# A change to a kernel

A Trainium2 kernel in raw Bass. Each change is traced through the code before it is run; then its result is given, and at the end why.

## The inputs

From the reference program:

~~~python
D_MODEL = 1024
BATCH = 1
SEQ = 1024
DEPTH = 1
DEC_BATCH = 1
DEC_SEQ = 32
PAST_LEN = 256
CHUNK = 64
GLA_HEADS = 4
GLA_DK = 128
GLA_DV = 128
GLA_RANK = 16
GLA_TAU = 16.0
SWA_HEADS = 8
SWA_KV_HEADS = 2
SWA_GROUP = SWA_HEADS // SWA_KV_HEADS
SWA_HD = 64
WINDOW = 128
SWA_BAND = WINDOW // CHUNK
ROPE_DIM = SWA_HD // 4
ROPE_THETA = 500000.0
MEM_TOKENS = 256
MEM_HEADS = 4
MEM_HD = 128
D_FF = 2816
CONV_W = 3
N_BRANCH = 3
ALPHA = (2 * DEPTH) ** 0.25
BETA = (8 * DEPTH) ** -0.25
LN_EPS = 1e-5
IN_SIZES = (GLA_HEADS * GLA_DK, GLA_HEADS * GLA_DK, GLA_HEADS * GLA_DV, GLA_HEADS * GLA_DV, GLA_RANK,
            SWA_HEADS * SWA_HD, SWA_KV_HEADS * SWA_HD, SWA_KV_HEADS * SWA_HD,
            MEM_HEADS * MEM_HD, N_BRANCH * D_MODEL)
IN_COLS = sum(IN_SIZES)
SPLIT_AT = tuple(int(c) for c in np.cumsum(IN_SIZES)[:-1])
kernel_name = "hybrid_gla_swa_mem_convffn_step"
_drawn_inputs = setup_inputs
def setup_inputs(seed: int = 0) -> dict:
    key = jax.random.key(seed)
    ks = iter(jax.random.split(key, 32))
    def nrm(shape, scale):
        return jax.random.normal(next(ks), shape, jnp.float32) * scale
    L, D, F = DEPTH, D_MODEL, D_FF
    return {
        "x_prompt": nrm((BATCH, SEQ, D), 1.0),
        "x_sample": nrm((DEC_BATCH, DEC_SEQ, D), 1.0),
        "cache_swa_k": nrm((L, DEC_BATCH, WINDOW, SWA_KV_HEADS, SWA_HD), 1.0),
        "cache_swa_v": nrm((L, DEC_BATCH, WINDOW, SWA_KV_HEADS, SWA_HD), 1.0),
        "state_gla": nrm((L, DEC_BATCH, GLA_HEADS, GLA_DK, GLA_DV), 1.0),
        "cache_mem_k": nrm((L, DEC_BATCH, MEM_TOKENS, MEM_HEADS, MEM_HD), 1.0),
        "cache_mem_v": nrm((L, DEC_BATCH, MEM_TOKENS, MEM_HEADS, MEM_HD), 1.0),
        "cache_ffn_conv": nrm((L, DEC_BATCH, CONV_W - 1, 2 * F), 1.0),
        "mem_prompt": nrm((BATCH, MEM_TOKENS, D), 1.0),
        "ln1_g": 1.0 + nrm((L, D), 0.02),
        "ln1_b": nrm((L, D), 0.02),
        "ln2_g": 1.0 + nrm((L, D), 0.02),
        "ln2_b": nrm((L, D), 0.02),
        "w_in": nrm((L, D, IN_COLS), D ** -0.5),
        "b_gate": nrm((L, N_BRANCH * D), 0.02),
        "w_gla_a2": nrm((L, GLA_RANK, GLA_HEADS * GLA_DK), GLA_RANK ** -0.5),
        "b_gla_a": nrm((L, GLA_HEADS * GLA_DK), 0.1),
        "gla_norm_g": 1.0 + nrm((L, GLA_DV), 0.02),
        "swa_sinks": nrm((L, SWA_HEADS), 0.5),
        "w_mem_kv": nrm((L, D, 2 * MEM_HEADS * MEM_HD), D ** -0.5),
        "w_br_gla": nrm((L, GLA_HEADS * GLA_DV, D), (GLA_HEADS * GLA_DV) ** -0.5),
        "w_br_swa": nrm((L, SWA_HEADS * SWA_HD, D), (SWA_HEADS * SWA_HD) ** -0.5),
        "w_br_mem": nrm((L, MEM_HEADS * MEM_HD, D), (MEM_HEADS * MEM_HD) ** -0.5),
        "w_o": nrm((L, D, D), D ** -0.5 * BETA),
        "w_up": nrm((L, D, 2 * F), D ** -0.5),
        "conv_w": nrm((L, CONV_W, 2 * F), CONV_W ** -0.5),
        "conv_b": nrm((L, 2 * F), 0.02),
        "w_down": nrm((L, F, D), F ** -0.5 * BETA),
    }
def setup_inputs(seed=0):
    import zlib
    import numpy as np
    out = dict(_drawn_inputs(seed))
    spreads = {}
    factors = {'ln1_g': 2.713,
     'ln1_b': 2.78,
     'ln2_g': 22.515,
     'ln2_b': 23.098,
     'b_gate': 8.0,
     'gla_norm_g': 24.195,
     'swa_sinks': 200.0,
     'conv_b': 6.538,
     'cache_mem_k': 3.519,
     'w_br_swa': 8.0}
    for name, (base, spread) in spreads.items():
        noise = np.random.default_rng([zlib.crc32(name.encode()), seed]).standard_normal(out[name].shape)
        drawn = base * np.exp(spread * noise) if base else spread * noise
        out[name] = __import__('jax').numpy.asarray(drawn.astype(out[name].dtype))
    for name, factor in factors.items():
        out[name] = (out[name] * factor).astype(out[name].dtype)
    return out
~~~

## The kernel

This version passes the check below. Parts that the changes do not touch are left out, as marked.

~~~python
from contextlib import ExitStack
import numpy as np
import concourse.bass as bass
from concourse import mybir
F32 = mybir.dt.float32
F32R = mybir.dt.float32r
I32 = mybir.dt.int32
ALU = mybir.AluOpType
ACT = mybir.ActivationFunctionType
AX_X = mybir.AxisListType.X
P = 128
D = 1024
KD = D // P
# ... lines 14 to 16 left out
TT = SAMPLE + DEC
GROUPS = ((0, 352), (352, 352), (704, TT - 704))
GW = GROUPS[2][1]
NT = SEQ // P
TF = TT + 2
DG = ((0, 384), (384, 384), (768, TF - 768))
DW = 384
BASE, HALF = (0, 512), (256, 274)
NA = 7
ORDER = (0, 1, 2, 3, 5, 4, 6)
FIRST_ORDER = (0, 1, 3, 2, 4, 5, 6)
TILES = (0, 1, 2, 3, 4, 5, 8, 6, 7)
# ... lines 29 to 35 left out
ROPE_DIM, ROPE_THETA, SWA_HD = 16, 500000.0, 64
# ... lines 37 to 51 left out
T_WO = 70
# ... lines 53 to 55 left out
def shape_constants():
    ident = np.eye(P, dtype=np.float32)
# ... lines 58 to 64 left out
    half = ROPE_DIM // 2
# ... lines 66 to 92 left out
class Semaphores:
    def __init__(self, sem):
        self.w_split_hi, self.w_split_lo = map(sem, ("w_split_hi", "w_split_lo"))
# ... lines 96 to 99 left out
        self.rows_turned, self.x_hi_done, self.x_lo_done = map(sem, ("rows_turned", "x_hi_done", "x_lo_done"))
# ... lines 101 to 123 left out
        self.k_out_ready, self.sample_turned = map(sem, ("k_out_ready", "sample_turned"))
        self.sample_ready, self.v_out_ready = map(sem, ("sample_ready", "v_out_ready"))
        self.y_scaled, self.y_shifted = map(sem, ("y_scaled", "y_shifted"))
        self.oh_split, self.ol_split, self.y_mm, self.part_done = map(sem, ("oh_split", "ol_split", "y_mm", "part_done"))
        self.acc_add, self.acc_ready, self.mix_hi_done = map(sem, ("acc_add", "acc_ready", "mix_hi_done"))
        self.mix_ready, self.gate_sig = map(sem, ("mix_ready", "gate_sig"))
        self.out_mm, self.out_free, self.r_done = map(sem, ("out_mm", "out_free", "r_done"))
        self.a_hi_done, self.a_lo_done = map(sem, ("a_hi_done", "a_lo_done"))
        self.stats_done, self.aggr_done, self.sd_done = map(sem, ("stats_done", "aggr_done", "sd_done"))
        self.rs_done, self.scaled = map(sem, ("rs_done", "scaled"))
        self.shifted, self.x1_turned, self.x1_acc_done = map(sem, ("shifted", "x1_turned", "x1_acc_done"))
        self.x_summed, self.a_summed, self.kept = map(sem, ("x_summed", "a_summed", "kept"))
        self.prod_mm = [sem(f"prod_mm{i}") for i in range(2)]
        self.snapped = [sem(f"snapped{i}") for i in range(2)]
        self.combined = [sem(f"combined{i}") for i in range(2)]
# ... lines 139 to 145 stand in the diff
        program(nc, I, O, ctx)
def program(nc, I, O, ctx):
    sem = lambda name: ctx.enter_context(nc.semaphore(name))
    X_BYTES, Z_BYTES, B_BYTES, RING_BYTES = 2 * KD * TT * 4, 16 * TT * 4, 12 * TT * 4, 6 * 4096
    X_AT = align(nc.sbuf_base)
    Z_AT = X_AT + X_BYTES
    B_AT = Z_AT + Z_BYTES
# ... lines 153 to 155 left out
    act_hi = at("act_hi", [P, KD, TT], F32R, offset=X_AT)
    act_lo = at("act_lo", [P, KD, TT], F32R, offset=X_AT + KD * TT * 4)
# ... lines 158 to 167 left out
    ident = small.take("ident", [P, P], F32)
# ... lines 169 to 260 left out
    wo_hi, wo_lo = wo[:, :, 0], wo[:, :, 1]
    WO_RING = (4, 5)
    WO_ORDER = (6, 7, 0, 1, 4, 5, 2, 3)
    WO_USE = (0, 1, 4, 5, 2, 3, 6, 7)
# ... lines 265 to 273 left out
    ln_st = [n.take(f"ln_st{i}", [P, 2, 6], F32) for i in range(2)]
    ln_mv = [n.take(f"ln_mv{i}", [P, 2], F32) for i in range(2)]
# ... lines 276 to 316 left out
    fm = [at(f"fm{i}", [P, KD, DW], F32, offset=B_AT + KD * DW * 4 * i) for i in range(2)]
    y_late = [at(f"y_late{i}", [P, D], F32, offset=X_AT + KD * TT * 4 + 4096 * i) for i in range(6)]
    y_rows = [rows[0], rows[1], rows[0]] + y_late
    psum = ctx.enter_context(nc.psum_tensor("banks", [P, 8, 512], F32))
    bank = lambda b: psum[:, b, :]
# ... lines 322 to 349 left out
    def tok(t):
        return (SAMPLE, DEC) if isinstance(t, int) and t == NT else (t * P, P)
    def rope_ready(c):
        return PS_ATT + 3 * ATT_CHUNKS.index(c) + 3
# ... lines 354 to 360 stand in the diff
    X_ORDER = tuple((0, j) for j in (0, 1, 2, 6, 3, 4, 5)) + tuple((1, j) for j in range(NA))
    X0, H0 = 9, 9 + len(X_ORDER)
    D0 = T_FFN
    W0 = T_WO // 2 + 1
    KEPT = 16 * 9
    def wo_at(t):
        return TT - P if t == NT else t * P
    def mix_bank(p):
        return 4 - 2 * (p % 2)
    def x1_block(s, kh, ch):
        w = HALF[s]
        return x1f[s][:, 4 * kh:4 * kh + 4, ch * w:ch * w + w]
# ... lines 373 to 379 stand in the diff
        return 32 * (W0 + 1) if isinstance(c, int) and c < 2 else c * 16 + 32 * (W0 + 1)
    def wait_raw(engine, c, par):
        if par:
            engine.wait_ge(raw_b_landed, raw_count(c, par))
        else:
            for half in range(2):
                engine.wait_ge(w_landed[half], raw_count(c, par))
# ... lines 387 to 392 left out
    def passes(q_):
        g, rest = divmod(q_, 22)
        mh, k2 = divmod(rest, 11)
        return g, mh, k2
    def h_of(q_):
        if q_ < 22:
            return (q_,) + (q_ // 11, q_ % 11)
        if 33 <= q_ < 44:
            return (q_ - 11, 2, q_ - 33)
        return None
    @block.sync
    def _(sp):
        def load(turn, slot, halves):
            if not (isinstance(turn, int) and turn == 0):
                sp.wait_ge(q.w_split_lo, tile_of(turn, slot) - 1)
# ... lines 408 to 416 left out
        sp.dma_start(ident[:, :], I["c_ident"]).then_inc(q.consts, 16)
# ... lines 418 to 438 left out
        for half in range(2):
            sp.dma_start(wa2[RANK * half:RANK * (half + 1), :], I["w_gla_a2"][0]).then_inc(q.gla_consts, 16)
# ... lines 441 to 458 left out
        last = gate_loop(T_GATE_A // 2, 0, 8, gate_st, PS_GATE_A)
# ... lines 460 to 485 left out
        last = gate_loop(T_GATE_B // 2, 16, 4, gate_st2, PS_GATE_B)
# ... lines 487 to 540 left out
        def raw_pair(c, par):
            for half in range(2):
                for i in range(2):
                    sp.dma_start(raw4(par, half, i),
                                 w_up[:, 4 * i:4 * i + 4, bass.ds(c * P + half * DFF, P)]).then_inc(raw_b_landed if par else w_landed[half], 16)
        sp.wait_ge(q.w_split_lo, T_FFN)
# ... lines 547 to 576 left out
        def down(q_):
            g, mh, k2 = passes(q_)
            dst = w_raw[q_ % 2][:, :, :].rearrange("p (s k) c -> p s (k c)", s=2)
            if q_ >= 2:
                sp.wait_ge(q.w_split_lo, D0 + q_ - 1)
            for s in range(2):
                sp.dma_start(dst[:, s, :], w_down[:, 2 * k2 + s, 512 * mh:512 * mh + 512]).then_inc(w_landed[q_ % 2], 16)
        def load_h(n_, g, k2):
# ... lines 585 to 587 left out
            if g == 0:
                sp.wait_ge(q.kept, KEPT + 16 * (2 * k2 + 2))
            sp.dma_start(h_raw[n_ % 2][:, :, 0:w], h_keep[:, 2 * k2:2 * k2 + 2, c:c + w]).then_inc(h_landed[n_ % 2], 16)
        def load_x1(g, mm):
            c, w = DG[g]
            sp.dma_start(fm[g % 2][:, mm, 0:w], x1_keep[:, mm, c:c + w]).then_inc(x1_back, 16)
        sp.wait_ge(q.a_lo_done, a_count(LAST - 1, 6))
# ... lines 595 to 604 left out
        for q_ in range(4, ND):
# ... lines 606 to 613 left out
            if q_ == 40:
                sp.wait_ge(q.rows_turned, 9 + 3)
# ... lines 616 to 620 left out
            if q_ == 9:
                sp.wait_ge(q.prod_mm[1], NF * NA)
# ... lines 623 to 628 left out
        for t in range(6, 9):
            if t in LN2_POOL:
                sp.wait_ge(q.y_shifted, LN2_POOL.index(t) + 1)
            else:
                sp.wait_ge(q.shifted, 9 + sum(x not in LN2_POOL for x in range(t + 1)))
            if t < NT:
                sp.dma_start(O["y_prompt"][0, t * P:(t + 1) * P, :], y_rows[t][:, :]).then_inc(y_stored, 16)
            else:
                sp.dma_start(O["y_sample"][0], y_rows[t][0:DEC, :]).then_inc(y_stored, 16)
        sp.wait_ge(y_stored, 16 * 4)
# ... lines 639 to 661 stand in the diff
        for k in range(15):
            c = ROPE_CHUNKS[k // 3]
            g0, w = GROUPS[k % 3]
            pool.wait_ge(q.rope_mm, k + 1)
            pool.tensor_tensor(z[:, c, g0:g0 + w], z[:, c, g0:g0 + w], cos[:, g0:g0 + w], ALU.mult).then_inc(q.rope_cos, 1)
        def att_stage(t, b):
            c, w = tok(t)
# ... lines 669 to 706 left out
        pool.wait_ge(q.k_out_ready, 1)
        pool.dma_start(O["p_swa_k"][0, 0].rearrange("t h d -> t (h d)"), k_out[:, :]).then_inc(q.stored, 16)
        pool.dma_start(O["s_swa_k"][0, 0, P - DEC:P].rearrange("t h d -> t (h d)"), k_out_s[:, :]).then_inc(q.stored, 16)
        def a_sums12(c, par, sums=a_sum):
            a11, a21, a22 = raw4(par, 0, 0), raw4(par, 1, 0), raw4(par, 1, 1)
            wait_raw(pool, c, par)
            if not (isinstance(c, int) and c == 0):
                pool.wait_ge(q.a_lo_done, c * NA - 1)
            pool.tensor_tensor(sums[0], a21, a22, ALU.add).then_inc(q.a_summed, 1)
            if isinstance(c, int) and c == 0:
                pool.wait_ge(q.out_mm, 9)
# ... lines 718 to 752 left out
        pool.wait_ge(q.tails_ready, 2)
# ... lines 754 to 768 left out
    def _(pe):
# ... lines 770 to 825 left out
        def gla_tile(t, w, s_in, s_out, fill):
# ... lines 827 to 863 left out
            for h in range(H):
                pe.matmul(bank4(6)[:, h, 0:w], v_tok[0:w, h, :], att[0:w, h, 0:w], start=(h == 0), stop=False,
                          skip_group_check=True)
# ... lines 867 to 928 left out
        for n_ in range(2, 10):
# ... lines 930 to 997 left out
        def sample_keys():
# ... lines 999 to 1005 left out
            pe.transpose(bank(7)[:, P:2 * P], k_hist[:, :], ident[:, :]).then_inc(q.sample_turned, 1)
# ... lines 1007 to 1053 left out
        pe.transpose(bank(4)[0:DEC, P:2 * P], ks_s[:, P:P + DEC], ident[:, :]).then_inc(q.k_turned, 1)
        def merge_tile(turn, slot, k, y0, first):
# ... lines 1056 to 1058 left out
            for j in range(2):
                for gi, (c, w) in enumerate(GROUPS):
# ... lines 1061 to 1065 left out
                    if not (isinstance(y0, int) and y0 + y < 4):
                        pe.wait_ge(q.part_done, y0 + (y - 3))
# ... lines 1068 to 1075 left out
            for k in range(6):
                merge_tile(i * 3 + (T_MERGE // 2 + k // 2), k % 2, k, i * 36, False)
        def rows_turn(t, b, src, c0):
            c, w = tok(t)
# ... lines 1080 to 1101 stand in the diff
            pe.wait_ge(q.x1_acc_done, p)
# ... lines 1103 to 1117 stand in the diff
            if j == 1 and not (isinstance(c, int) and c == 0):
                pe.wait_ge(q.combined[s], c * 3)
            if j == 2:
                pe.wait_ge(q.snapped[s], c * 4 + 1)
            if j == 4:
                pe.wait_ge(q.snapped[s], c * 4 + 3)
            if j == 6:
                pe.wait_ge(q.combined[s], c * 3 + 2)
            b = bank_b(s) if j in (1, 5) else bank_c(s) if j == 3 else bank_a(par, s)
            fresh = j in (0, 1, 3)
            out = bank(b)[:, 0:w]
            for k in range(4):
                for n_, (a, x) in enumerate(((a_hi, xs_hi), (a_hi, xs_lo), (a_lo, xs_hi))):
                    last = pe.matmul(out, a[j][:, k, :], x[s][j][:, k, :], start=fresh and k == 0 and n_ == 0,
                                     stop=k == 3 and n_ == 2, skip_group_check=True)
            last.then_inc(q.prod_mm[s], 1)
        for j in range(5):
            block_product(0, 0, 0, j, True)
        x1(8)
        block_product(0, 0, 0, 5, True)
# ... lines 1138 to 1148 stand in the diff
        def r2(t):
            g = t // 3
            pe.wait_ge(q.out_free, 8 * (g + 1))
# ... lines 1152 to 1157 stand in the diff
            for s in range(2):
                last = pe.transpose(bank(0)[0:88, s * P:(s + 1) * P], tails[:, 2 * s:2 * s + 2, :].rearrange("p r j -> p (r j)"),
                                    ident[:, :])
            last.then_inc(q.tails_turned, 1)
        for q_ in range(ND):
            g, mh, k2 = passes(q_)
            c, w = DG[g]
            slot = q_ % 2
            wh, wl = (x[slot][:, :, :].rearrange("p (s k) c -> p s (k c)", s=2) for x in (w_hi, w_lo))
            pe.wait_ge(q.w_split_lo, D0 + q_ + 1)
            if h_of(q_):
                pe.wait_ge(q.x_lo_done, H0 + h_of(q_)[0] + 1)
            if k2 == 0:
# ... lines 1171 to 1176 left out
                if q_ == 22:
                    pe.wait_ge(q.tails_ready, 2)
                if q_ == 44:
                    pe.wait_ge(q.x_lo_done, H0 + 33)
                if g:
                    pe.wait_ge(q.out_free, 4 * (2 * g - 1 + mh))
                if g and mh:
                    pe.wait_ge(q.scaled, 9 + 3 * g)
            for mm in range(4):
                for s in range(2):
                    k = 2 * k2 + s
                    last = product(bank(4 * mh + mm)[:, 0:w], wh[:, s, mm * P:(mm + 1) * P], wl[:, s, mm * P:(mm + 1) * P],
                                   h_hi[g % 2][:, k, 0:w], h_lo[g % 2][:, k, 0:w], k == 0, k == NF - 1)
                if k2 == 10 and mm < 3:
                    last.then_inc(q.out_mm, 1)
# ... lines 1192 to 1201 stand in the diff
            if used is not None:
                act.wait_ge(*used)
            act.wait_ge(w_landed[slot], (turn + 1) * 32)
            dst = w_hi[slot] if dst is None else dst
            act.activation(dst[:, :, :], w_raw[slot][:, :, :], ACT.Copy).then_inc(q.w_split_hi, 1)
        for t in range(9):
            c, w = tok(t)
            act.wait_ge(q.rows_turned, t + 1)
            act.activation(act_hi[:, :, c:c + w], pair8(2 + 2 * (t % 2))[:, :, 0:w], ACT.Copy).then_inc(q.x_hi_done, 1)
# ... lines 1211 to 1213 left out
        act.activation(prm[:, :], bank(6)[:, 0:NPRM], ACT.Copy).then_inc(q.prm_ready, 1)
# ... lines 1215 to 1229 left out
        for gi, (c, w) in enumerate(GROUPS):
            s = PS_GA + gi
            act.wait_ge(q.proj_done, s + 1)
            act.activation(ga_T[0:2 * RANK, c:c + w], bank(gi % 2)[0:2 * RANK, 0:w], ACT.Copy).then_inc(q.proj_free, 1)
        def gate_out(s, par, gi, staging, stored):
# ... lines 1235 to 1238 left out
            act.activation(staging[gi][:, 0:w], bank(par)[:, 0:w], ACT.Copy).then_inc(q.proj_free, 1)
        def gla_tile(t, fill):
# ... lines 1241 to 1244 left out
            act.activation(sp_a[0:w, :], bank(2)[0:w, :], ACT.Abs).then_inc(q.abs_done, 1)
# ... lines 1246 to 1290 left out
        for n_ in range(2, 10):
# ... lines 1292 to 1303 left out
        for t in range(2):
            act.wait_ge(q.proj_done, PS_MEM + t + 1)
            act.activation(mk_rows[:, t, :], bank(6 + t), ACT.Copy).then_inc(q.proj_free, 1)
# ... lines 1307 to 1396 left out
        def wo_split(k):
            act.wait_ge(*wo_landed(k))
            act.activation(wo_hi[:, k, :], wo_raw(k), ACT.Copy).then_inc(q.w_split_hi, 1)
        def mix_out(mm):
# ... lines 1401 to 1403 left out
            act.activation(act_hi[:, bass.ds(mm, 1), :], mix_acc[:, bass.ds(mm, 1), :], ACT.Copy).then_inc(q.mix_hi_done, 1)
# ... lines 1405 to 1414 left out
        act.activation(k_out_s[:, :], bank(4)[0:DEC, P:2 * P], ACT.Copy).then_inc(q.k_out_ready, 1)
# ... lines 1416 to 1427 left out
        act.wait_ge(q.part_done, 72)
# ... lines 1429 to 1435 left out
        def ln_sd_step(b, w, lt):
            act.wait_ge(q.aggr_done, lt + 1)
            act.activation(ln_sd[b][0:w, :], ln_mv[b][0:w, 1:2], ACT.Sqrt, bias=eps[0:w, 0:1]).then_inc(q.sd_done, 1)
        def x1_out(p):
            c, w = tok(TILES[p])
            act.wait_ge(q.x1_turned, p + 1)
            act.activation(x1_cols(c, w), pair8(6)[:, :, P - w:P], ACT.Copy).then_inc(q.x1_acc_done, 1)
        def a_split(c, par, j, sums=a_sum):
            first = isinstance(c, int) and c == 0
            if j in (0, 3, 6):
                wait_raw(act, c, par)
                src = raw4(par, j // 6, int(j > 0))
            else:
                place = {1: 0, 2: 1, 5: 2, 4: 3}[j]
                act.wait_ge(q.a_summed, c * 4 + place + 1)
                src = sums[place % 2]
            if not first:
                act.wait_ge(q.prod_mm[1], c * NA - NA + j + 1)
            elif j == 4:
                act.wait_ge(q.x1_turned, 8)
            elif j == 5:
                act.wait_ge(q.scaled, 9)
            elif j == 6:
                act.wait_ge(q.x1_turned, 9)
            act.activation(a_hi[j][:, :, :], src, ACT.Copy).then_inc(q.a_hi_done, 1)
        def x_split(s, j):
# ... lines 1462 to 1474 stand in the diff
                act.wait_ge(q.x1_acc_done, 4)
                x_split(0, 0)
                a_split(0, 0, 0)
                a_split(0, 0, 1, a_sum_first)
            if p == 5:
                x_split(0, 1)
                x_split(0, 2)
# ... lines 1482 to 1487 left out
        def snap_out(c, s, n_, dst, src, w):
            act.wait_ge(q.prod_mm[s], c * NA + (1, 2, 3, 7)[n_])
            if n_ == 0 and not (isinstance(c, int) and c == 0):
                act.wait_ge(q.combined[s], c * 3)
            act.activation(dst, bank(src)[:, 0:w], ACT.Copy).then_inc(q.snapped[s], 1)
        def p1_out(c, par, s):
            snap_out(c, s, 0, snap[:, 0, 256 * s:256 * s + HALF[s]], bank_a(par, s), HALF[s])
        def p5_out(c, par, s):
            snap_out(c, s, 1, snap[:, 1, 256 * s:256 * s + HALF[s]], bank_b(s), HALF[s])
        def u2_out(c, par, s):
            snap_out(c, s, 2, snap_u[:, 256 * s:256 * s + HALF[s]], bank_a(par, s), HALF[s])
        def c21_out(c, par, s):
            snap_out(c, s, 3, u[par][1][:, GAP + BASE[s]:GAP + BASE[s] + HALF[s]], bank_a(par, s), HALF[s])
        def tap(c, par, half):
            j = c + half * NF
            if half == 0:
                for s in range(2):
                    act.wait_ge(q.combined[s], c * 3 + 3)
                if not (isinstance(c, int) and c == 0):
                    act.wait_ge(q.hmul_done, c)
            else:
                for s in range(2):
                    act.wait_ge(q.snapped[s], c * 4 + 4)
                if not (isinstance(c, int) and c == 0):
                    act.wait_ge(q.kept, c * 16 + KEPT)
            act.wait_ge(q.u_edged, c * 6 + 3 * half + 3)
            act.activation(conv[half][:, :], u[par][half][:, GAP:GAP + TF], ACT.Identity, scale=prm[:, bass.ds(j + PW2, 1)],
                           bias=prm[:, bass.ds(j + PCB, 1)]).then_inc(q.tap_done, 1)
        def gelu(c):
            act.wait_ge(q.conv_done, c * 4 + 2)
            act.activation(conv[0][:, :], conv[0][:, :], ACT.Gelu_apprx_tanh).then_inc(q.gelu_done, 1)
# ... lines 1519 to 1523 left out
        p5_out(0, 0, 0)
        a_split(0, 0, 4, a_sum_first)
        snap_out(0, 0, 2, snap_u_first, bank_a(0, 0), HALF[0])
        a_split(0, 0, 5, a_sum_first)
        x1_out(8)
        a_split(0, 0, 6)
        act.wait_ge(q.x1_acc_done, 9)
# ... lines 1531 to 1556 stand in the diff
            p1_out(c, par, 0)
            p1_out(c, par, 1)
            if not last:
                a_split(c + 1, nxt, 0)
            p5_out(c, par, 0)
            gelu(c - 1)
            p5_out(c, par, 1)
# ... lines 1564 to 1578 left out
        def d_split(q_):
            act.wait_ge(w_landed[q_ % 2], 32 * (W0 + NF // 2 + q_ // 2 + 1))
            if q_ >= 2:
                act.wait_ge(q.d_mm, q_ - 1)
            else:
                act.wait_ge(q.prod_mm[1], LAST * NA + 1 + q_)
            act.activation(w_hi[q_ % 2][:, :, :], w_raw[q_ % 2][:, :, :], ACT.Copy).then_inc(q.w_split_hi, 1)
        def h_split(n_, g, k2):
            w = DG[g][1]
            act.wait_ge(h_landed[n_ % 2], 16 * (n_ // 2 + 1))
            if g == 0:
                act.wait_ge(q.prod_mm[1], LAST * NA + 4)
            elif g == 1:
                act.wait_ge(q.prod_mm[1], NF * NA)
                act.wait_ge(q.combined[1], 3 * NF)
# ... lines 1594 to 1600 stand in the diff
        window(LAST - 1, 0)
        window(LAST, 1, True)
        d_split(0)
        h_split(*h_of(0))
        d_split(1)
        h_split(*h_of(1))
        c21_out(LAST, 1, 0)
# ... lines 1608 to 1622 stand in the diff
                for s in range(2):
                    act.activation(tails_T[s][:, :], bank(0)[0:88, s * P:(s + 1) * P], ACT.Copy).then_inc(q.tails_ready, 1)
            if g and mh == 0:
                if k2 in (4, 6, 8):
                    t = 3 * (g - 1) + (k2 - 4) // 2
                    ln_sd_step(t % 2, tok(t)[1], 9 + t)
# ... lines 1629 to 1637 left out
    def _(dve):
        def split_lo(turn, slot, src=None, dst=None):
# ... lines 1640 to 1642 left out
            dve.tensor_tensor(dst[:, :, :], w_raw[slot][:, :, :], src[:, :, :].bitcast(F32), ALU.subtract).then_inc(q.w_split_lo, 1)
# ... lines 1644 to 1666 left out
        def gla_tile(t, split):
# ... lines 1668 to 1672 left out
            dve.scalar_tensor_tensor(la[0:w, :], bank(2)[0:w, :], 0.0, sp_l[0:w, :], ALU.min, ALU.subtract).then_inc(q.la_ready, 1)
# ... lines 1674 to 1733 left out
        for n_ in range(2, 10):
# ... lines 1735 to 1826 left out
        def wo_split(k):
            dve.wait_ge(q.w_split_hi, T_WO + WO_ORDER.index(k) + 1)
            dve.tensor_tensor(wo_lo[:, k, :], wo_raw(k), wo_hi[:, k, :].bitcast(F32), ALU.subtract).then_inc(q.w_split_lo, 1)
        def mix_lo(mm):
            dve.wait_ge(q.mix_hi_done, mm + 1)
            chunk = bass.ds(mm, 1)
            dve.tensor_tensor(act_lo[:, chunk, :], mix_acc[:, chunk, :], act_hi[:, chunk, :].bitcast(F32), ALU.subtract)\
                .then_inc(q.mix_ready, 1)
        def merge_tile(i, k, first):
            pair, br = k // 3, k % 3
            for j in range(2):
                mm = i * 4 + (2 * pair + j)
                dve.wait_ge(q.gate_sig, i * 12 + (2 * k + j + 1))
                for gi, (c, w) in enumerate(GROUPS):
# ... lines 1841 to 1845 left out
                    if br == 0:
                        dve.tensor_tensor(total, src, gate, ALU.mult).then_inc(q.part_done, 1)
# ... lines 1848 to 1851 left out
                    dve.tensor_tensor(p, src, gate, ALU.mult).then_inc(q.part_done, 1)
                    dve.wait_ge(q.part_done, y + 1)
# ... lines 1854 to 1874 left out
        wo_split(4)
        wo_split(5)
        mix_lo(6)
# ... lines 1878 to 1889 stand in the diff
            dve.scalar_tensor_tensor(buf, src, ln_mv[b][0:w, 0:1], ln_g[0:w, :], ALU.subtract, ALU.mult).then_inc(q.scaled, 1)
        def inverse_sd(lt, b, w):
            dve.wait_ge(q.sd_done, lt + 1)
            if lt - 11 in LN2_POOL:
                dve.wait_ge(q.y_scaled, LN2_POOL.index(lt - 11) + 1)
            dve.reciprocal(ln_rs[b][0:w, :], ln_sd[b][0:w, :]).then_inc(q.rs_done, 1)
        def shift(lt, b, w, buf):
            dve.wait_ge(q.rs_done, lt + 1)
            dve.wait_ge(q.scaled, lt + 1)
            dve.scalar_tensor_tensor(buf, buf, ln_rs[b][0:w, 0:1], ln_b[0:w, :], ALU.mult, ALU.add).then_inc(q.shifted, 1)
        def ln1_stats(p):
            buf, b = rows[p % 2], mix_bank(p)
            dve.wait_ge(q.out_mm, p + 1)
            dve.wait_ge(x_landed[p % 2], 16 * (p // 2 + 2))
            dve.scalar_tensor_tensor(buf[:, :], buf[:, :], ALPHA, psum[:, b:b + 2, :].rearrange("p b c -> p (b c)"),
                                     ALU.mult, ALU.add).then_inc(q.r_done, 1)
            dve.wait_ge(q.r_done, p + 1)
# ... lines 1907 to 1916 left out
        def a_low(c, par, j, sums=a_sum):
            dve.wait_ge(q.a_hi_done, a_count(c, j))
            src = raw4(par, j // 6, int(j > 0)) if j in (0, 3, 6) else sums[{1: 0, 2: 1, 5: 0, 4: 1}[j]]
            dve.tensor_tensor(a_lo[j][:, :, :], src, a_hi[j][:, :, :].bitcast(F32), ALU.subtract).then_inc(q.a_lo_done, 1)
        def x_sum(s, j):
            b11, b12, b21, b22 = (x1_block(s, kh, ch) for kh in range(2) for ch in range(2))
            d = xs_sum[s]
            if j == 1:
                dve.wait_ge(q.x1_acc_done, (4, 9)[s])
                dve.tensor_tensor(d[1], b12, b11, ALU.subtract).then_inc(q.x_summed, 1)
            if j == 2:
# ... lines 1928 to 1934 stand in the diff
                dve.tensor_tensor(d[4], b22, b12, ALU.subtract).then_inc(q.x_summed, 1)
        def x_low(s, j):
            dve.wait_ge(q.x_hi_done, X0 + X_ORDER.index((s, j)) + 1)
            if j in (0, 3, 5):
                src = x1_block(s, int(j > 0), int(j == 5))
            else:
                if j in (1, 2):
                    dve.wait_ge(q.x_summed, 4 * s + j + 1)
                src = xs_sum[s][j]
            dve.tensor_tensor(xs_lo[s][j], src, xs_hi[s][j].bitcast(F32), ALU.subtract).then_inc(q.x_lo_done, 1)
        def combine(c, par, s, n_):
            w, base = HALF[s], BASE[s]
            dve.wait_ge(q.prod_mm[s], c * NA + (4, 5, 6)[n_])
            dve.wait_ge(q.snapped[s], c * 4 + n_ + 1)
            if n_ == 0 and s == 0 and not (isinstance(c, int) and c < 2):
                dve.wait_ge(q.u_edged, c * 6 - 6)
                dve.wait_ge(q.tap_done, c * 2 - 2)
            kept_u = snap_u_first if isinstance(c, int) and c == 0 and s == 0 else snap_u[:, :]
            other = (snap[:, 0], snap[:, 1], kept_u)[n_][:, 256 * s:256 * s + w]
            src = bank((bank_c(s), bank_a(par, s), bank_b(s))[n_])[:, 0:w]
            at_ = base + (0, w, w)[n_]
            dve.tensor_tensor(u[par][n_ % 2][:, GAP + at_:GAP + at_ + w], src, other, ALU.add).then_inc(q.combined[s], 1)
        def taps(c, par, half):
            j = c + half * NF
            buf, dst = u[par][half], conv[half]
            dve.wait_ge(q.tap_done, c * 2 + half + 1)
            dve.scalar_tensor_tensor(dst[:, :], buf[:, 0:TF], prm[:, bass.ds(j + PW0, 1)], dst[:, :], ALU.mult, ALU.add)\
                .then_inc(q.conv_done, 1)
            dve.wait_ge(q.conv_done, c * 4 + 2 * half + 1)
            dve.scalar_tensor_tensor(dst[:, :], buf[:, 1:TF + 1], prm[:, bass.ds(j + PW1, 1)], dst[:, :], ALU.mult, ALU.add)\
                .then_inc(q.conv_done, 1)
        def h_mul(c):
            dve.wait_ge(q.gelu_done, c + 1)
            dve.wait_ge(q.conv_done, c * 4 + 4)
            dve.tensor_tensor(conv[1][:, :], conv[0][:, :], conv[1][:, :], ALU.mult).then_inc(q.hmul_done, 1)
# ... lines 1970 to 1998 left out
        combine(0, 0, 0, 0)
        combine(0, 0, 0, 1)
        a_low(0, 0, 6)
        x_sum(1, 1)
        x_low(1, 0)
# ... lines 2004 to 2029 stand in the diff
            if not last:
                a_low(c + 1, nxt, 0)
            taps(c - 1, nxt, 1)
            if not last:
                a_low(c + 1, nxt, 1)
            h_mul(c - 1)
# ... lines 2036 to 2050 left out
        def d_low(q_):
            dve.wait_ge(q.w_split_hi, D0 + q_ + 1)
            if q_ < 2:
                dve.wait_ge(q.prod_mm[1], LAST * NA + 3 + q_)
            dve.tensor_tensor(w_lo[q_ % 2][:, :, :], w_raw[q_ % 2][:, :, :], w_hi[q_ % 2][:, :, :].bitcast(F32), ALU.subtract)\
                .then_inc(q.w_split_lo, 1)
        def h_low(n_, g, k2):
            w = DG[g][1]
            dve.wait_ge(q.x_hi_done, H0 + n_ + 1)
            if g == 0:
                dve.wait_ge(q.prod_mm[0], LAST * NA + 6)
            dve.tensor_tensor(h_lo[g % 2][:, 2 * k2:2 * k2 + 2, 0:w], h_raw[n_ % 2][:, :, 0:w],
                              h_hi[g % 2][:, 2 * k2:2 * k2 + 2, 0:w].bitcast(F32), ALU.subtract).then_inc(q.x_lo_done, 1)
        def fm_add(n_, mm):
            g, mh = divmod(n_, 2)
            w = DG[g][1]
            if mm < 3:
                dve.wait_ge(q.out_mm, 9 + 3 * n_ + mm + 1)
# ... lines 2069 to 2072 left out
            dve.scalar_tensor_tensor(dst, dst, ALPHA, bank(4 * mh + mm)[:, 0:w], ALU.mult, ALU.add).then_inc(q.out_free, 1)
        def ln2_stats(t):
            b, w = t % 2, tok(t)[1]
            dve.wait_ge(q.rows_turned, 9 + t + 1)
            stats(9 + t, b, w, [bank(LN2_BANKS[t] + s)[0:w, :] for s in range(2)])
        def ln2_gain(t):
            b, w = t % 2, tok(t)[1]
            if t == 2:
                dve.wait_ge(y_first, 16)
            if t == 3:
                dve.wait_ge(q.d_mm, 44)
            src = psum[0:w, LN2_BANKS[t]:LN2_BANKS[t] + 2, :].rearrange("p b c -> p (b c)")
            gain(9 + t, b, w, y_rows[t][0:w, :], src, 64)
        def ln2_scale(t):
# ... lines 2087 to 2093 stand in the diff
        window(LAST - 1, 0)
        window(LAST, 1, True)
        d_low(0)
        h_low(*h_of(0))
# ... lines 2098 to 2109 stand in the diff
                    fm_add(q_ // 11 - 1, mm)
            if g and mh == 0:
                if k2 in (4, 6, 8):
                    t = 3 * (g - 1) + (k2 - 4) // 2
                    ln2_stats(t)
# ... lines 2115 to 2126 stand in the diff
_OUTS = (("y_prompt", (1, SEQ, D)), ("y_sample", (1, DEC, D)),
         ("p_swa_k", (1, 1, P, 2, 64)), ("p_swa_v", (1, 1, P, 2, 64)), ("p_gla", (1, 1, H, P, P)),
         ("p_mem_k", (1, 1, MEM, H, P)), ("p_mem_v", (1, 1, MEM, H, P)), ("p_ffn_conv", (1, 1, 2, 2 * DFF)),
# ... lines 2130 to 2143 left out
~~~

## The check

Each version is built for the chip and then run in the instruction-level simulator with its race detector on. The run must end, and the outputs must be finite and agree with the reference within bounds. A version can fail by a data race, a semaphore race, a deadlock, NaN or inf, wrong values, a read of memory that it has not written, or a refusal by the build. The simulator fills memory that was never written with NaN and refuses most reads of bytes that still belong to an earlier tile.

## Change 1, to the kernel above

~~~diff
--- before.py
+++ after.py
@@ -139,7 +139,7 @@
         self.u_edged, self.tap_done, self.conv_done = map(sem, ("u_edged", "tap_done", "conv_done"))
         self.gelu_done, self.hmul_done, self.d_mm = map(sem, ("gelu_done", "hmul_done", "d_mm"))
         self.mem_used, self.cleared, self.tails_turned = map(sem, ("mem_used", "cleared", "tails_turned"))
-        self.tails_ready = sem("tails_ready")
+        self.tails_ready, self.half_turned = map(sem, ("tails_ready", "half_turned"))
         self.st_state, self.st_memk, self.st_memv, self.stored = map(sem, ("st_state", "st_memk", "st_memv", "stored"))
 def build(nc, I, O):
     with ExitStack() as ctx:
@@ -354,7 +354,7 @@
     def keep_cols(t):
         return (SAMPLE, TF - SAMPLE) if t == NT else (t * P, P + GAP if t == NT - 1 else P)
     block = ctx.enter_context(nc.Block())
-    LN2_POOL = (0, 1, 2, 3, 4, 6)
+    LN2_POOL = (0, 1, 2, 3, 4, 6, 7)
     LN2_BANKS = (4, 6, 4, 4, 6, 4, 0, 2, 4)
     LAST = NF - 1
     ND = 6 * 11
@@ -373,7 +373,9 @@
     def x1_cols(c, w):
         return x1f[0][:, :, c:c + w] if c < 512 else x1f[1][:, :, c - 512:c - 512 + w]
     def a_count(c, j):
-        return FIRST_ORDER.index(j) + 1 if isinstance(c, int) and c == 0 else c * NA + (ORDER.index(j) + 1)
+        if isinstance(c, int) and c < 2:
+            return FIRST_ORDER.index(j) + 1 if c == 0 else NA + j + 1
+        return c * NA + (ORDER.index(j) + 1)
     def raw_count(c, par):
         if par:
             return 64 if isinstance(c, int) and c < 2 else c * 32 + 32
@@ -639,23 +641,28 @@
         sp.wait_ge(y_first, 16)
     @block.gpsimd
     def _(pool):
-        def gla_stage(t):
+        def gla_in(t):
             c, w = tok(t)
             pool.wait_ge(q.la_mm, t)
             pool.tensor_copy(ga_s[:, 0:w], ga_T[:, bass.ds(c, w)]).then_inc(q.ga_staged, 1)
             pool.wait_ge(q.v_turned, t)
             pool.tensor_copy(v_s[:, :, 0:w], z[:, 8:12, bass.ds(c, w)]).then_inc(q.v_staged, 1)
+        def gla_gate(t):
+            c, w = tok(t)
             pool.wait_ge(q.erec_ready, t + 1)
             pool.wait_ge(q.gla_out, t)
             pool.tensor_tensor(silu[:, :, 0:w], z[:, 12:16, bass.ds(c, w)], er[:, :, 0:w], ALU.mult).then_inc(q.silu_ready, 1)
         pool.wait_ge(q.proj_free, PS_GATE_A)
-        gla_stage(0)
+        gla_in(0)
+        gla_gate(0)
         with pool.Fori(1, NT) as t:
-            gla_stage(t)
+            gla_in(t)
+            gla_gate(t)
+        gla_in(NT)
         pool.wait_ge(q.state_end, NT)
         pool.dma_start(O["p_gla"][0, 0].rearrange("h k v -> k h v"), S_a[:, :, :]).then_inc(q.st_state, 16)
         pool.dma_start(S_b[:, :, :], I["state_gla"][0, 0].rearrange("h k v -> k h v")).then_inc(q.state_in, 16)
-        gla_stage(NT)
+        gla_gate(NT)
         pool.wait_ge(q.state_mid, NT + 1)
         pool.dma_start(O["s_gla"][0, 0].rearrange("h k v -> k h v"), S_a[:, :, :]).then_inc(q.st_state, 16)
         pool.wait_ge(q.att_consts, 48)
@@ -1080,22 +1087,27 @@
             for k in range(KD):
                 last = pe.transpose(pair8(b)[0:w, k, :], src[:, k, c - c0:c - c0 + w], ident[:, :])
             last.then_inc(q.rows_turned, 1)
+        def wo_chunk(p, k):
+            c, b = wo_at(TILES[p]), mix_bank(p)
+            for n_, (x, w) in enumerate(((act_hi, wo_hi), (act_hi, wo_lo), (act_lo, wo_hi))):
+                for half in range(2):
+                    last = pe.matmul(bank(b + half), x[:, k, c:c + P], w[:, k, 512 * half:512 * half + 512],
+                                     start=k == WO_USE[0] and n_ == 0, stop=k == WO_USE[-1] and n_ == 2, skip_group_check=True)
+            return last
+        def wo_first():
+            pe.wait_ge(q.k_out_ready, 1)
+            pe.wait_ge(q.part_done, 72)
+            for k in WO_USE:
+                pe.wait_ge(q.mix_ready, k + 1)
+                pe.wait_ge(q.w_split_lo, T_WO + WO_ORDER.index(k) + 1)
+                for p in range(2):
+                    last = wo_chunk(p, k)
+                    if k == WO_USE[-1]:
+                        last.then_inc(q.out_mm, 1)
         def wo_tile(p):
-            c, b = wo_at(TILES[p]), mix_bank(p)
-            if p == 0:
-                pe.wait_ge(q.k_out_ready, 1)
-            elif p == 1:
-                pe.wait_ge(q.part_done, 72)
-            else:
-                pe.wait_ge(q.r_done, p - 1)
+            pe.wait_ge(q.r_done, p - 1)
             for k in WO_USE:
-                if p == 0:
-                    pe.wait_ge(q.mix_ready, k + 1)
-                    pe.wait_ge(q.w_split_lo, T_WO + WO_ORDER.index(k) + 1)
-                for n_, (x, w) in enumerate(((act_hi, wo_hi), (act_hi, wo_lo), (act_lo, wo_hi))):
-                    for half in range(2):
-                        last = pe.matmul(bank(b + half), x[:, k, c:c + P], w[:, k, 512 * half:512 * half + 512],
-                                         start=k == WO_USE[0] and n_ == 0, stop=k == WO_USE[-1] and n_ == 2, skip_group_check=True)
+                last = wo_chunk(p, k)
             last.then_inc(q.out_mm, 1)
         def x1(p):
             pe.wait_ge(q.shifted, p + 1)
@@ -1103,15 +1115,17 @@
             for k in range(KD):
                 last = pe.transpose(pair8(6)[:, k, :], rows[p % 2][:, k * P:(k + 1) * P], ident[:, :])
             last.then_inc(q.x1_turned, 1)
-        wo_tile(0)
-        for p in range(1, 9):
+        wo_first()
+        for p in range(2, 9):
             wo_tile(p)
+            if p == 2:
+                x1(0)
             x1(p - 1)
         def block_product(c, par, s, j, first=False):
             w = HALF[s]
             if first:
                 pe.wait_ge(q.x_lo_done, X0 + X_ORDER.index((s, j)) + 1)
-            if s == 0:
+            if s == 0 or (isinstance(c, int) and c == 1):
                 pe.wait_ge(q.a_lo_done, a_count(c, j))
             if j == 0 and not (isinstance(c, int) and c < 2):
                 pe.wait_ge(q.snapped[s], c * 4 - 4)
@@ -1138,11 +1152,13 @@
         block_product(0, 0, 0, 6, True)
         for j in range(NA):
             block_product(0, 0, 1, j, True)
+            block_product(1, 1, 0, j)
+        for j in range(NA):
+            block_product(1, 1, 1, j)
         def pair(c, par):
             for j in range(NA):
                 for s in range(2):
                     block_product(c, par, s, j)
-        pair(1, 1)
         with pe.Fori(1, NF // 2) as i:
             pair(i * 2, 0)
             pair(i * 2 + 1, 1)
@@ -1152,6 +1168,10 @@
             if t % 3 == 2 and t < 6:
                 pe.wait_ge(q.scaled, 9 + t - 1)
             rows_turn(t, LN2_BANKS[t], fm[g % 2], DG[g][0])
+        def late_turn(t, k):
+            c, w = tok(t)
+            return pe.transpose(bank(LN2_BANKS[t] + k // 4)[0:w, k % 4 * P:(k % 4 + 1) * P], fm[0][:, k, c - DG[2][0]:c - DG[2][0] + w],
+                                ident[:, :])
         def tails_turn():
             pe.wait_ge(q.u_edged, 6 * NF)
             pe.wait_ge(q.out_free, 4)
@@ -1192,10 +1212,21 @@
             last.then_inc(q.d_mm, 1)
             if g and mh == 0 and k2 in (1, 3, 5):
                 r2(3 * (g - 1) + k2 // 2)
+            if g == 2 and mh == 1 and k2 == 3:
+                pe.wait_ge(q.out_free, 20)
+                for t in (6, 7):
+                    for k in range(4):
+                        last = late_turn(t, k)
+                    last.then_inc(q.half_turned, 1)
             if q_ == 14:
                 tails_turn()
-        for t in range(6, 9):
-            r2(t)
+        for k in range(4, KD):
+            pe.wait_ge(q.out_free, 17 + k)
+            for t in (6, 7):
+                last = late_turn(t, k)
+                if k == KD - 1:
+                    last.then_inc(q.rows_turned, 1)
+        r2(8)
     @block.scalar
     def _(act):
         def split_hi(turn, slot, dst=None, used=None):
@@ -1462,13 +1493,15 @@
             if j in (0, 3, 5):
                 src = x1_block(s, int(j > 0), int(j == 5))
             else:
-                act.wait_ge(q.x_summed, 4 * s + {1: 1, 2: 2, 6: 3, 4: 4}[j])
+                act.wait_ge(q.x_summed, 4 * s + ({1: 1, 2: 2, 6: 3, 4: 4}, {1: 1, 2: 2, 4: 3, 6: 4})[s][j])
                 src = xs_sum[s][j]
             if s == 0:
                 act.wait_ge(q.out_mm, {3: 6, 4: 6, 5: 9}.get(j, 4))
             act.activation(xs_hi[s][j], src, ACT.Copy).then_inc(q.x_hi_done, 1)
         ln_sd_step(0, P, 0)
-        for p in range(1, 8):
+        ln_sd_step(1, P, 1)
+        x1_out(0)
+        for p in range(2, 8):
             x1_out(p - 1)
             ln_sd_step(p % 2, P, p)
             if p == 4:
@@ -1531,26 +1564,45 @@
         act.wait_ge(q.cleared, 3)
         x_split(1, 0)
         x_split(1, 1)
-        x_split(1, 2)
-        p1_out(0, 0, 1)
         act.wait_ge(q.kept, 16 * 8)
         c21_out(0, 0, 0)
+        p1_out(0, 0, 1)
+        a_split(1, 1, 0)
+        x_split(1, 2)
+        p1_out(1, 1, 0)
+        p5_out(0, 0, 1)
+        a_split(1, 1, 1)
         x_split(1, 3)
-        p5_out(0, 0, 1)
+        p5_out(1, 1, 0)
+        a_split(1, 1, 2)
+        u2_out(0, 0, 1)
         x_split(1, 4)
-        a_split(1, 1, 0)
+        u2_out(1, 1, 0)
+        a_split(1, 1, 3)
         x_split(1, 5)
-        u2_out(0, 0, 1)
-        a_split(1, 1, 1)
+        a_split(1, 1, 4)
         x_split(1, 6)
-        a_split(1, 1, 2)
-        a_split(1, 1, 3)
         a_split(1, 1, 5)
         act.wait_ge(q.kept, KEPT)
-        tap(0, 0, 0)
-        a_split(1, 1, 4)
         c21_out(0, 0, 1)
         a_split(1, 1, 6)
+        tap(0, 0, 0)
+        c21_out(1, 1, 0)
+        def second_window():
+            tap(0, 0, 1)
+            p1_out(1, 1, 1)
+            a_split(2, 0, 0)
+            gelu(0)
+            p5_out(1, 1, 1)
+            a_split(2, 0, 1)
+            u2_out(1, 1, 1)
+            a_split(2, 0, 2)
+            a_split(2, 0, 3)
+            a_split(2, 0, 5)
+            a_split(2, 0, 4)
+            tap(1, 1, 0)
+            c21_out(1, 1, 1)
+            a_split(2, 0, 6)
         def window(c, par, last=False):
             nxt = 1 - par
             tap(c - 1, nxt, 1)
@@ -1594,7 +1646,7 @@
             else:
                 act.wait_ge(q.d_mm, 22)
             act.activation(h_hi[g % 2][:, 2 * k2:2 * k2 + 2, 0:w], h_raw[n_ % 2][:, :, 0:w], ACT.Copy).then_inc(q.x_hi_done, 1)
-        window(1, 1)
+        second_window()
         with act.Fori(1, NF // 2 - 1) as i:
             window(i * 2, 0)
             window(i * 2 + 1, 1)
@@ -1608,15 +1660,18 @@
         tap(LAST, 1, 0)
         c21_out(LAST, 1, 1)
         tap(LAST, 1, 1)
+        h_split(*h_of(2))
+        d_split(2)
         gelu(LAST)
         def ln2_out(t):
             act.wait_ge(q.scaled, 9 + t + 1)
             act.wait_ge(q.rs_done, 9 + t + 1)
             act.activation(y_rows[t][:, :], y_rows[t][:, :], ACT.Identity, scale=ln_rs[t % 2][:, 0:1]).then_inc(q.y_scaled, 1)
         for q_ in range(2, ND):
-            d_split(q_)
-            if h_of(q_):
-                h_split(*h_of(q_))
+            if q_ > 2:
+                d_split(q_)
+                if h_of(q_):
+                    h_split(*h_of(q_))
             g, mh, k2 = passes(q_)
             if q_ == 18:
                 act.wait_ge(q.tails_turned, 1)
@@ -1878,12 +1933,14 @@
         wo_split(2)
         mix_lo(7)
         wo_split(3)
+        def aggregate(lt, b, w):
+            dve.wait_ge(q.stats_done, lt + 1)
+            dve.bn_aggr(ln_mv[b][0:w, :], ln_st[b][0:w, :, :]).then_inc(q.aggr_done, 1)
         def stats(lt, b, w, halves):
             for s in range(2):
                 last = dve.bn_stats(ln_st[b][0:w, s, :], halves[s])
             last.then_inc(q.stats_done, 1)
-            dve.wait_ge(q.stats_done, lt + 1)
-            dve.bn_aggr(ln_mv[b][0:w, :], ln_st[b][0:w, :, :]).then_inc(q.aggr_done, 1)
+            aggregate(lt, b, w)
         def gain(lt, b, w, buf, src, consts):
             dve.wait_ge(q.aggr_done, lt + 1)
             dve.wait_ge(q.ln_consts, consts)
@@ -1928,7 +1985,7 @@
                 dve.wait_ge(q.x_summed, 4 * s + 1)
                 dve.tensor_tensor(d[2], b22, d[1], ALU.subtract).then_inc(q.x_summed, 1)
             if j == 6:
-                dve.wait_ge(q.x_summed, 4 * s + 2)
+                dve.wait_ge(q.x_summed, 4 * s + 2 + s)
                 dve.tensor_tensor(d[6], b21, d[2], ALU.subtract).then_inc(q.x_summed, 1)
             if j == 4:
                 dve.wait_ge(q.out_mm, 6)
@@ -2004,26 +2061,46 @@
         combine(0, 0, 0, 2)
         x_sum(1, 2)
         x_low(1, 1)
-        x_sum(1, 6)
+        a_low(1, 1, 0)
         x_low(1, 2)
+        a_low(1, 1, 1)
         x_low(1, 3)
         x_sum(1, 4)
+        a_low(1, 1, 2)
         x_low(1, 4)
-        a_low(1, 1, 0)
-        x_low(1, 5)
-        a_low(1, 1, 1)
-        x_low(1, 6)
-        a_low(1, 1, 2)
+        a_low(1, 1, 3)
         dve.wait_ge(q.kept, KEPT)
         for par in range(2):
             for half in range(2):
                 last = dve.memset(u[par][half][:, 0:GAP], 0.0)
         last.then_inc(q.cleared, 1)
-        for n_ in range(3):
-            combine(0, 0, 1, n_)
-        for j in ORDER[3:]:
-            a_low(1, 1, j)
+        combine(0, 0, 1, 0)
+        combine(1, 1, 0, 0)
+        x_low(1, 5)
+        a_low(1, 1, 4)
+        x_sum(1, 6)
+        combine(0, 0, 1, 1)
+        x_low(1, 6)
+        combine(1, 1, 0, 1)
+        a_low(1, 1, 5)
+        combine(0, 0, 1, 2)
+        a_low(1, 1, 6)
+        combine(1, 1, 0, 2)
         dve.wait_ge(q.cleared, 4)
+        def second_window():
+            taps(0, 0, 0)
+            a_low(2, 0, 0)
+            taps(0, 0, 1)
+            a_low(2, 0, 1)
+            h_mul(0)
+            a_low(2, 0, 2)
+            combine(1, 1, 1, 0)
+            a_low(2, 0, 3)
+            combine(1, 1, 1, 1)
+            a_low(2, 0, 5)
+            a_low(2, 0, 4)
+            combine(1, 1, 1, 2)
+            a_low(2, 0, 6)
         def window(c, par, last=False):
             nxt = 1 - par
             taps(c - 1, nxt, 0)
@@ -2087,7 +2164,7 @@
             inverse_sd(9 + t, t % 2, tok(t)[1])
             if t not in LN2_POOL:
                 shift(9 + t, t % 2, tok(t)[1], y_rows[t][0:tok(t)[1], :])
-        window(1, 1)
+        second_window()
         with dve.Fori(1, NF // 2 - 1) as i:
             window(i * 2, 0)
             window(i * 2 + 1, 1)
@@ -2098,12 +2175,15 @@
         d_low(1)
         h_low(*h_of(1))
         taps(LAST, 1, 0)
+        h_low(*h_of(2))
+        d_low(2)
         taps(LAST, 1, 1)
-        h_mul(LAST)
-        for q_ in range(2, ND):
+        for q_ in range(3, ND):
             d_low(q_)
             if h_of(q_):
                 h_low(*h_of(q_))
+            if q_ == 3:
+                h_mul(LAST)
             g, mh, k2 = passes(q_)
             if q_ >= 11 and k2 == 1:
                 for mm in range(4):
@@ -2115,12 +2195,22 @@
                     ln2_gain(t)
                 if k2 in (5, 7, 9):
                     ln2_scale(3 * (g - 1) + (k2 - 5) // 2)
+            if g == 2 and mh == 1 and k2 == 4:
+                for t in (6, 7):
+                    dve.wait_ge(q.half_turned, t - 5)
+                    dve.bn_stats(ln_st[t % 2][:, 0, :], bank(LN2_BANKS[t]))
         for mm in range(4):
             fm_add(5, mm)
-        for t in range(6, 9):
-            ln2_stats(t)
+        for t in (6, 7):
+            dve.wait_ge(q.rows_turned, 9 + t + 1)
+            dve.bn_stats(ln_st[t % 2][:, 1, :], bank(LN2_BANKS[t] + 1)).then_inc(q.stats_done, 1)
+            aggregate(9 + t, t % 2, P)
+        for t in (6, 7):
             ln2_gain(t)
             ln2_scale(t)
+        ln2_stats(8)
+        ln2_gain(8)
+        ln2_scale(8)
 _INS = ("x_prompt", "x_sample", "cache_swa_k", "cache_swa_v", "state_gla", "cache_mem_k", "cache_mem_v", "cache_ffn_conv",
         "mem_prompt", "ln1_g", "ln1_b", "ln2_g", "ln2_b", "w_in", "b_gate", "w_gla_a2", "b_gla_a", "gla_norm_g",
         "swa_sinks", "w_mem_kv", "w_br_gla", "w_br_swa", "w_br_mem", "w_o", "w_up", "conv_w", "conv_b", "w_down")
~~~

### Trace

1. Hunks in order.
 - Semaphores: `half_turned` is added.
 - `LN2_POOL` gains tile 7.
 - `a_count` gives chunk 1 the plain order 0..6.
 - Pool: `gla_stage` is split into `gla_in`/`gla_gate`; `gla_in(NT)` moves ahead of `wait_ge(q.state_end, NT)`.
 - PE: `wo_first` runs output tiles 0 and 1 together in banks 4,5 and 2,3; `x1(0)` moves after `wo_tile(2)`.
 - PE: chunk 0 half 1 is interleaved with chunk 1 half 0; an `a_lo_done` wait is added for c == 1.
 - PE: `late_turn` transposes tiles 6 and 7 into banks 0-3, `half_turned` is raised, and the tail is rewritten.
 - ACT: `x_split` gets a per-half map for `x_summed`; `ln_sd_step(1)` precedes `x1_out(0)`; the start of the FFN is reordered, with `second_window`; `h_split`/`d_split` for q_ = 2 move earlier.
 - DVE: `aggregate` is split out; `x_sum(s, 6)` waits `4*s+2+s`; the start of the FFN is reordered; `h_mul(LAST)` moves; early `bn_stats` are added for tiles 6 and 7.

2. GLA split. `gla_in(NT)` waits `la_mm >= 8` and `v_turned >= 8`, which tile 7 raises, before it overwrites `ga_s` and `v_s`. Neither needs the state DMA, and `gla_gate(NT)` keeps both of its waits. No read is moved ahead of its writer in the printed lines.

3. `wo_first`. Tile 0 had waited `k_out_ready >= 1` (bank 4 read by ACT) and tile 1 `part_done >= 72`; both now precede the first matmul. `wo_chunk` has start at `k == WO_USE[0] and n_ == 0`, once per bank, as banks 4,5 and 2,3 are distinct. `out_mm` goes 1 then 2. `wo_tile(2)` reuses bank 4 after `r_done >= 1`, and `wo_tile(3)` reuses bank 2 after `r_done >= 2`. These close.

4. Could `x1` and `ln_sd_step` lock? ACT runs sd(0), sd(1), `x1_out(0)`. sd(1) needs `aggr_done >= 2`, hence `out_mm >= 2`, given without any `x1`. PE `x1(1)` waits `x1_acc_done >= 1`, given by `x1_out(0)`. No cycle is visible here; the DVE loop over tiles is left out.

5. The A order for chunk 1. ACT splits j = 0,1,2,3,4,5,6 and DVE lows the same order, so `a_count(1, j) = 8 + j` matches both. `a_split(1, 1, j)` waits `prod_mm[1] >= j + 1`, so `a_hi[j]` is overwritten only after `block_product(0, 0, 1, j)`. Pool's `a_sums12(2)` waits `a_lo_done >= 13`: in the new order the 13th is j = 5, so both sums of chunk 1 are already consumed. The Pool lines for sums 5 and 4 are left out.

6. The X sums for half 1. In `x_sum`, each call raises `x_summed` by one. Half 0 has the four sums 1,2,6,4, as the ACT map says (value 4 for j = 4). Half 1 now runs as follows in the DVE text: `x_sum(1, 1)` makes 5, `x_sum(1, 2)` makes 6, then `x_sum(1, 4)` makes 7 and `x_sum(1, 6)` makes 8. The new ACT map asks 4 + 1, 2, 3, 4 for j = 1, 2, 4, 6, which agrees. `x_sum(1, 6)` waits 4 + 2 + 1 = 7, met by `x_sum(1, 4)`.

7. Who else counts `x_summed`? `x_low` does, and no hunk edits it: `if j in (1, 2): dve.wait_ge(q.x_summed, 4 * s + j + 1)`. For s = 1, j = 1 the wait is 6. `x_sum(1, 2)` stands ahead of `x_low(1, 1)`, so it is met. For s = 1, j = 2 the wait is 7.

8. Before the change the DVE text ran `x_sum(1, 2)`, `x_low(1, 1)`, `x_sum(1, 6)`, `x_low(1, 2)`: the 7th increment was `x_sum(1, 6)`, ahead of the wait. After it, the text runs `x_sum(1, 2)`, `x_low(1, 1)`, `a_low(1, 1, 0)`, `x_low(1, 2)`, `a_low(1, 1, 1)`, `x_low(1, 3)`, `x_sum(1, 4)`. At `x_low(1, 2)` the semaphore stands at 6. The next increment, `x_sum(1, 4)`, sits behind the wait on the same engine.

9. Can the 7th come from elsewhere? Every printed increment of `x_summed` is in `x_sum`, on DVE. An extra one in left-out lines would also break the passing counts: the old `x_low(0, 2)` waits 3, exactly the third sum, and ACT waits 4 for j = 4. The Trainium skill's PSUM page says that VectorE's queue is strict FIFO, so `x_sum(1, 4)` cannot overtake the wait.

10. Is the wait reached? `x_low(1, 0)` gives `x_lo_done` for half 1 j = 0, so PE runs `block_product(0, 0, 1, 0)` and `prod_mm[1]` becomes 1. ACT passes `c21_out(0, 0, 0)`, `p1_out(0, 0, 1)` and `a_split(1, 1, 0)` (needs `prod_mm[1] >= 1`), so `a_hi_done` reaches 8 and `a_low(1, 1, 0)` passes. ACT's `x_split(1, 2)` needs `x_summed >= 6`, present. So DVE reaches the wait for 7 and stays. PE then waits in `block_product(0, 0, 1, 2, True)` for `x_lo_done`, and ACT and Pool stop behind PE and DVE.

11. Remaining places, briefly. `half_turned`: PE at q_ = 58 waits `out_free >= 20`, given by `fm_add(4)` at DVE q_ = 56; DVE waits 1 and 2 at q_ = 59; banks 0-3 are idle while mh = 1 uses banks 4-7. The tail waits `out_free` 21..24 against `fm_add(5)`. `r2(8)` waits 24 before bank 4. For tile 8, `inverse_sd` waits `y_scaled >= 6`, tile 6's entry. SP's `shifted` wait for tile 8 is 9 + 2 = 11 (tiles 5 and 8). These close, though the run does not get that far.

12. Weighing. The one certain fault is step 8: on every schedule DVE waits for `x_summed >= 7` ahead of its own instruction that would make it 7. No earlier race shows in the printed lines. The forecast is a deadlock at the FFN start.

Verdict before the run: it deadlocks (chance of passing: 3 in 100).

### Result

The version deadlocked.

~~~text
DeadlockException: Deadlock detected!
simulate(): machine quiescent with 17 timeline(s) still parked — deadlock:
  core 0 I-12006: parked on SemWait { wait: SyncWait { sync_type: semaphore, id: 212, ant_name: Some("x_summed"), wait_mode: sem_ge_imm, wait_value: Some(7), wait_reg: None }, receive_overhead_ns: 7 }
  core 0 I-1378: parked on SemWait { wait: SyncWait { sync_type: semaphore, id: 203, ant_name: Some("a_lo_done"), wait_mode: sem_ge_imm, wait_value: Some(9), wait_reg: None }, receive_overhead_ns: 8 }
  core 0 I-6322: parked on SemWait { wait: SyncWait { sync_type: semaphore, id: 203, ant_name: Some("a_lo_done"), wait_mode: sem_ge_imm, wait_value: Some(9), wait_reg: None }, receive_overhead_ns: 12 }
  core 0 I-754: parked on SemWait { wait: SyncWait { sync_type: semaphore, id: 203, ant_name: Some("a_lo_done"), wait_mode: sem_ge_imm, wait_value: Some(14), wait_reg: None }, receive_overhead_ns: 0 }
[cut]
~~~

## Trying a fix

Step 8 found this: I-12006, parked on `x_summed` for 7, is `x_low(1, 2)`. That wait likely protects `d[2]`, read by `x_sum(1, 6)`, from an overlapping `xs_lo`, so the repair restores sum 6 before it, with matching counts, rather than lowering the wait.

~~~diff
--- before.py
+++ after.py
@@ -1494,5 +1494,5 @@
                 src = x1_block(s, int(j > 0), int(j == 5))
             else:
-                act.wait_ge(q.x_summed, 4 * s + ({1: 1, 2: 2, 6: 3, 4: 4}, {1: 1, 2: 2, 4: 3, 6: 4})[s][j])
+                act.wait_ge(q.x_summed, 4 * s + {1: 1, 2: 2, 6: 3, 4: 4}[j])
                 src = xs_sum[s][j]
             if s == 0:
@@ -1986,5 +1986,5 @@
                 dve.tensor_tensor(d[2], b22, d[1], ALU.subtract).then_inc(q.x_summed, 1)
             if j == 6:
-                dve.wait_ge(q.x_summed, 4 * s + 2 + s)
+                dve.wait_ge(q.x_summed, 4 * s + 2)
                 dve.tensor_tensor(d[6], b21, d[2], ALU.subtract).then_inc(q.x_summed, 1)
             if j == 4:
@@ -2062,4 +2062,5 @@
         x_sum(1, 2)
         x_low(1, 1)
+        x_sum(1, 6)
         a_low(1, 1, 0)
         x_low(1, 2)
@@ -2079,5 +2080,4 @@
         x_low(1, 5)
         a_low(1, 1, 4)
-        x_sum(1, 6)
         combine(0, 0, 1, 1)
         x_low(1, 6)
~~~

The half 1 sums become 1, 2, 6, 4 again, making 5 to 8. `x_low(1, 2)` finds 7, `x_sum(1, 6)` needs 6, and ACT needs 8 for j = 4 and 7 for j = 6, all supplied earlier. The interleaving stays. The remaining risk is a second fault in the reordered window or the tail, where buffer overlays and some waits are left out; the printed counts close. Chance of passing: 77 in 100.

The patched version passed the check.

The run confirms that the counts close and that the reordered start and the tail now finish; it was not run on a chip. The patch cures the fault. It gives up only the later place of `x_sum(1, 6)`, with the wait and the ACT map that served it; the interleaving stays. That a lower wait would expose `d[2]` to an overlapping `xs_lo` is a guess at left-out lines, and no run tested it.

## Why change 1 failed

A wait for a count must have enough increments that do not depend on the waiting engine getting past it. The rule comes from the code's counts, with the skill's PSUM page for VectorE's strict FIFO queue. Before the change, the text order protected `x_low`: `x_sum(1, 6)` stood ahead of `x_low(1, 2)`. A chip would hang too (not run).

The trace in hindsight. The forecast was right. Steps 7 to 9 decided it.

Step 10 is false where it says "PE then waits in `block_product(0, 0, 1, 2, True)` for `x_lo_done`". The interleaved loop reaches `block_product(1, 1, 0, 1)` first, after `block_product(0, 0, 1, 1)`. It needs `a_lo_done` >= 9, while `a_low(1, 1, 0)` left 8. The message lists 9.

Steps 2, 4 and 5 rested partly on left-out lines. The tail in step 11 was not reached in the failing run; the patched version keeps those lines and passed.

To carry over. When a change reorders calls that raise a counting semaphore, list every wait on it, those in unedited helpers too, and count for each wait the increments that can come before the waiting engine gets past it. On the same in-order engine these are only the ones that stand ahead of the wait; one from another engine counts if nothing in its way needs that wait to pass.
